# A change to a kernel

A Trainium2 kernel in raw Bass. Each change is traced through the code before it is run; then its result is given, and at the end why.

## The inputs

From the reference program:

~~~python
D_MODEL = 1024
BATCH = 1
SEQ = 512
DEPTH = 2
GRID_W = 64
CTX_LEN = 256
HEAD_DIM = 64
N_HEADS_TOTAL = D_MODEL // HEAD_DIM
A_HEADS = N_HEADS_TOTAL // 2
A_KV_HEADS = A_HEADS // 4
A_REP = A_HEADS // A_KV_HEADS
B_HEADS = N_HEADS_TOTAL // 4
C_HEADS = N_HEADS_TOTAL // 4
DIFF_DIM = HEAD_DIM // 2
WIN_H_MAX = 8
WIN_W = 16
Q_BLOCK = 128
FFN_DIM = ((8 * D_MODEL // 3 + 127) // 128) * 128
ROPE_THETA = 10000.0
EPS = 1e-6
IN_SIZES = (A_HEADS * HEAD_DIM, A_KV_HEADS * HEAD_DIM, A_KV_HEADS * HEAD_DIM,
            B_HEADS * HEAD_DIM, B_HEADS * HEAD_DIM, B_HEADS * HEAD_DIM,
            C_HEADS * HEAD_DIM, C_HEADS * HEAD_DIM, C_HEADS * HEAD_DIM)
IN_COLS = A_HEADS * HEAD_DIM + 2 * A_KV_HEADS * HEAD_DIM + 3 * B_HEADS * HEAD_DIM + 3 * C_HEADS * HEAD_DIM
CHUNK = 64
QBLOCK = 128
MIX_WIDTH = D_MODEL
CONV_WIDTH = MIX_WIDTH // 4
CONV_K = 3
ATT_WIDTH = (MIX_WIDTH - CONV_WIDTH) // 2
DSA_HEADS = ATT_WIDTH // HEAD_DIM
ROPE_DIM = HEAD_DIM // 4
def setup_inputs(seed=0):
    out = dict(first_inputs(seed))
    for name, value in second_inputs(seed + 1).items():
        if name != "x":
            out[name + "_2"] = value
    return out
def setup_inputs(seed=0):
    import zlib
    import numpy as np
    out = dict(_drawn_inputs(seed))
    spreads = {}
    factors = {'b_ada': 3.048,
     'g_norm1': 8.0,
     'gq_a': 8.0,
     'gk_a': 8.0,
     'gq_b': 8.0,
     'gk_b': 8.0,
     'rpb_b': 8.0,
     'gq_c': 8.0,
     'gk_c': 8.0,
     'lambda_q1': 8.0,
     'lambda_k1': 8.0,
     'lambda_q2': 8.0,
     'lambda_k2': 6.825,
     'g_subln': 21.672,
     'g_norm2': 8.0,
     'conv_b': 8.0,
     'rel_bias_2': 3.241}
    for name, (base, spread) in spreads.items():
        noise = np.random.default_rng([zlib.crc32(name.encode()), seed]).standard_normal(out[name].shape)
        drawn = base * np.exp(spread * noise) if base else spread * noise
        out[name] = __import__('jax').numpy.asarray(drawn.astype(out[name].dtype))
    for name, factor in factors.items():
        out[name] = (out[name] * factor).astype(out[name].dtype)
    return out
~~~

## The kernel

This version passes the check below. Parts that the changes do not touch are left out, as marked.

~~~python
import math
from contextlib import ExitStack
import numpy as np
import concourse.bass as bass
from concourse import mybir
F32 = mybir.dt.float32
F32R = mybir.dt.float32r
I32 = mybir.dt.int32
ALU = mybir.AluOpType
ACT = mybir.ActivationFunctionType
AX = mybir.AxisListType
P = 128
D = 1024
KT = D // P
SEQ = 512
CTX = 256
MEM = 256
DEPTH = 2
GRID_W = 64
HEAD = 64
# ... lines 21 to 23 left out
FT = FFN // P
# ... lines 25 to 116 left out
            add(("mix_in", l), "w_in_2", l, 0, KT, tile["pieces"])
# ... lines 118 to 125 left out
        for step in ffn_steps(GROUPS_2, 1):
# ... lines 127 to 148 left out
GROUPS_2 = [(0, 8), (8, 8), (16, 8), (24, 8)]
# ... lines 150 to 181 left out
    before = [m for m in range(j) if m % 2 == j % 2 and ("blk" in tiles[m] or is_value(tiles[m]))]
# ... lines 183 to 194 left out
CHUNKS, IDS = weight_chunks()
# ... lines 196 to 208 left out
def build(nc, A, out, counts):
# ... lines 210 to 215 left out
    def mark(name, key, by=1):
        totals[name] = totals.get(name, 0) + by
        assert (name, key) not in marked, (name, key)
        marked.add((name, key))
        counts[name, key] = totals[name]
        return sems[name], by
    def at(name, key):
        if strict:
            return sems[name], counts[name, key]
        return sems[name], counts.get((name, key), 1)
    marked = set()
    strict = bool(counts)
    with ctx:
        def sb(name, shape, dt=F32, where=ctx):
            return where.enter_context(nc.sbuf_tensor(name, shape, dt))
        sb("align", [P, 96])
        XT = sb("x_t", [P, KT, SEQ])
        CT = sb("ctx_t", [P, KT, CTX])
        HH = sb("h_hi", [P, KT, SEQ], F32R)
# ... lines 235 to 241 left out
        PACK = sb("const_sb", [P, 8 * P + 64 + 2 + 6 + 1])
# ... lines 243 to 250 left out
        EPSC = sb("eps_cols", [P, 4])
# ... lines 252 to 259 left out
        TOK = sb("tok_stats", [P, 11, 4])
        WARM = sb("table_warm", [P, 16])
        PS = ctx.enter_context(nc.psum_tensor("psum", [P, 8, 512], F32))
        IDENT, FLIP, BLK64, BLK32, PAIR, HALF_D, HALF_I, CAUSAL = (PACK[:, i * P:(i + 1) * P] for i in range(8))
# ... lines 264 to 314 left out
        DMASK = sb("sel_mask", [P, 4, SEQ], where=ph)
# ... lines 316 to 319 left out
        ROPE2 = sb("rope_2", [P, 4, SEQ], where=ph)
        BNS = sb("slice_stats", [P, 4, KT, 6], where=ph)
        TOKMV = sb("mean_var", [P, 4, 2], where=ph)
# ... lines 323 to 334 left out
        OUTS = sb("out_nat", [P, 4, D], where=ph)
# ... lines 336 to 342 left out
        for name in ("w_hi", "w_lo", "w_used", "consts_in", "lam_in", "rows_in", "first_rows_in", "gains_in", "x_in", "ctx_in", "mem_in",
                     "bias_in", "rel_in", "rope_in", "tab_in", "bias2_in", "pad_written", "rel_written", "rel_flipped", "zeroed", "x_ready", "first_turned", "first_used", "ada_rows", "ada_turned", "ada_taken", "v_turned", "mem_hi_made", "mem_lo_made", "turned", "turned_taken", "param_step", "param_act",
                     "ada_done", "sq_ready", "sum_step", "stat_done", "tok_step", "tok_var", "tok_std", "tok_rstd", "tok_mean", "rstd_spread", "mean_spread",
                     "ln_turned", "ln_stat", "norm_step", "norm_mid", "h_hi", "h_lo", "h_lo_pool",
                     "lin_done", "raw_copied", "raw_squared", "v_copied", "blk_done", "blk_std", "qk_step",
                     "rot_done", "rope_step", "scores_done", "bias_step", "neg_max", "exp_done", "mix_step", "sum_recip", "recip_turned", "recip_copied",
# ... lines 349 to 356 stand in the diff
                     "conv_b": A["conv_b"].rearrange("l (r p) -> (l r) p", p=P),
                     "conv_w_2": A["conv_w_2"].rearrange("l t (r p) -> (l t r) p", p=P),
                     "c": A["c"].rearrange("b (r p) -> (b r) p", p=P),
                     "c_ctx": A["c_ctx"].rearrange("(r p) -> r p", p=P)}
        FIRST_ROWS = ("c", "c_ctx", "b_ada", "g_norm1", "g_norm2")
        def row_pieces(name):
            c0, n = PCOL[name]
            view = ROW_VIEWS[name] if name in ROW_VIEWS else A[name].rearrange("l (r p) -> (l r) p", p=P)
# ... lines 365 to 373 left out
        def _(sp):
            def rest_of_rows():
                for name in PCOL:
                    if name not in FIRST_ROWS + ("gains",):
                        for a, to, view in row_pieces(name):
                            sp.dma_start(to, view).then_inc(*mark("rows_in", (name, a), 16))
                for i, name in enumerate(("lambda_q1", "lambda_k1", "lambda_q2", "lambda_k2")):
                    for l in range(DEPTH):
                        sp.dma_start(LAMV[:, l, i, :], A[name][l:l + 1, :].broadcast_to([P, 32])).then_inc(
# ... lines 383 to 385 left out
            for i in range(4):
                if i == 3:
                    sp.wait_ge(*at("turned", "first_rows"))
                    rest_of_rows()
                w = A["w_ada"][0, :, i * 4 * P:(i + 1) * 4 * P].rearrange("(k p) n -> p k n", p=P)
                sp.dma_start(WA[:, i, :, :], w).then_inc(*mark(f"ada_in{i}", "first", 16))
            def table(l, n):
                if n == 0:
                    if l == 0:
                        sp.wait_ge(*at("first_used", ADA_FIRST - 1))
                    else:
                        sp.wait_ge(*at("h_hi", (("n1", "c", l), 0)))
                if n < 4:
                    sp.dma_start(ROPE[:, n, :], A["const_rope"][:, n, :]).then_inc(*mark("rope_in", (l, n), 16))
                    return
                if (l, n) == (0, 4):
                    sp.wait_ge(*at("pad_written", "rpb"))
# ... lines 403 to 410 left out
            for c, (name, layer, k0, nk, pieces) in enumerate(CHUNKS):
                if c - 1 in tables:
                    table(*tables[c - 1])
                if c == rel[6]:
                    sp.wait_ge(*at("zeroed", "rows"))
                    sp.dma_start(RELR[:, 127:127 + REL_SIZE], A["rel_reversed"].rearrange("l h r -> (l h) r")).then_inc(
                        *mark("rel_in", "last", 16))
                if c == rel[20]:
                    sp.wait_ge(*at("zeroed", "rel"))
                    sp.dma_start(REL_PAD[:, :], RELR[:, :]).then_inc(*mark("rel_written", "last", 16))
                if c >= NRAW:
                    sp.wait_ge(*at("w_used" if CHUNKS[c - NRAW][0] == "w_ada" else "w_lo", c - NRAW))
                if name == "w_out":
                    src = pieces[0][2]
                    w = A[name][layer, :, src:src + P]
                    for half in range(2):
                        sp.dma_start(RAW[64 * half:64 * half + 64, c % NRAW, 0:4, :],
                                     w[256 * half:256 * half + 256, :].rearrange("(k p) n -> p k n", p=64)).then_inc(
                                         *mark(f"w_loaded{c % NRAW}", (c, half), 16))
                    sp.dma_start(RAW[:, c % NRAW, 4:KT, :], w[512:D, :].rearrange("(k p) n -> p k n", p=P)).then_inc(
                        *mark(f"w_loaded{c % NRAW}", c, 16))
                    continue
                if name == "w_ada":
                    src = pieces[0][2]
                    w = A[name][layer, k0 * P:(k0 + nk) * P, src:src + 4 * P].rearrange("(k p) n -> p k n", p=P)
                    sp.dma_start(wide(RAW[:, c % NRAW]), w).then_inc(*mark(f"w_loaded{c % NRAW}", c, 16))
                    continue
                for n, (dst, width, src) in enumerate(pieces):
                    w = A[name][layer, k0 * P:(k0 + nk) * P, src:src + width].rearrange("(k p) n -> p k n", p=P)
# ... lines 440 to 450 stand in the diff
        def tok(S):
            return TOK[:, RMS.index(S), 0:TOKENS[S[1]] // P]
        LN_MEAN, LN_VAR, LN_STD, LN_SHIFT = (TOK[:, len(RMS) + i, :] for i in range(4))
# ... lines 454 to 461 left out
        def ln_bank(S):
            return 0 if S[0] == "ln3" else 4
        def ln_stat_bank(S, k):
            return ln_bank(S) + 1 + 2 * (k % 2)
        def lo_on_pool(S, k):
            return S[0] in ("ln2", "ln3") and k % 4 != 3
# ... lines 468 to 654 left out
        def _(pool):
# ... lines 656 to 663 left out
            def short_conv(l):
                for m in range(2):
                    cb, cc, ch = (QK2[:, 13 + 2 * i + m, :] for i in range(3))
                    tap_of = QK2[:, 4, :]
                    for i in range(3):
                        pool.wait_ge(*at("raw_copied", (("mix_in", l), 8 + 2 * i + m)))
                    own("cv_step", (l, m, "u"), nc.gpsimd.tensor_tensor(cc, cc, ch, ALU.mult))
                    own("cv_step", (l, m, 2), nc.gpsimd.tensor_scalar(ch, cc, prm("conv_w_2", l * 6 + 4 + m), None, ALU.mult))
                    pool.wait_ge(*at("idx_relu", (l, len(INDEX_STEPS) - 1)))
                    for back, tap in ((1, 1), (2, 0)):
                        own("cv_step", (l, m, tap, "scaled"), nc.gpsimd.tensor_scalar(
                            tap_of, cc, prm("conv_w_2", l * 6 + 2 * tap + m), None, ALU.mult))
                        own("cv_step", (l, m, tap), nc.gpsimd.tensor_tensor(ch[:, back:SEQ], ch[:, back:SEQ],
                                                                          tap_of[:, 0:SEQ - back], ALU.add))
                    own("cv_step", (l, m, "y"), nc.gpsimd.tensor_tensor(ch, ch, cb, ALU.mult))
            for c, (name, _, _, nk, _) in enumerate(CHUNKS):
                if c in norms:
                    S = norms[c]
                    for k in range(KT):
                        if lo_on_pool(S, k):
                            pool.wait_ge(*at("x_ready", (S, k)))
                            nc.gpsimd.tensor_tensor(HL[:, k, :], XT[:, k, :], HH[:, k, :].bitcast(F32),
                                                    ALU.subtract).then_inc(*mark("h_lo_pool", (S, k)))
                for l in range(DEPTH):
# ... lines 688 to 691 left out
                pool.wait_ge(*at("w_hi", c))
                step = 2 if name in ("w_in", "w_in_2") else 4 if c in IDS["ffn", "c", 0] and nk == KT else nk
                for k in range(0, nk, step):
# ... lines 695 to 700 stand in the diff
                for k in range(nk):
                    if k == 4 and amid is not None:
                        amid()
                    if ready is not None:
                        pe.wait_ge(*ready(k))
                    if normed is not None:
                        pe.wait_ge(*at("h_lo_pool" if lo_on_pool(normed, k) else "h_lo", (normed, k)))
                    for n, (a, b) in enumerate(((0, 0), (0, 1), (1, 0))):
# ... lines 709 to 720 left out
            def first_tiles(cs, T, normed):
                ws = [weights(c) for c in cs[:2]]
                for k in range(KT):
                    pe.wait_ge(*at("h_hi", (normed, k)))
# ... lines 725 to 728 left out
                    pe.wait_ge(*at("h_lo_pool" if lo_on_pool(normed, k) else "h_lo", (normed, k)))
# ... lines 730 to 744 left out
            def keep_busy(n, bank):
                for _ in range(n):
                    pe.matmul(PS[:, bank, :], IDENT, PACK[:, 0:4 * P], start=True, stop=True)
# ... lines 748 to 770 left out
            def spread(S):
                pe.wait_ge(*at("tok_rstd", S))
                tok_rows(7, tok(S)).then_inc(*mark("rstd_spread", S))
                if S != ("n1", "c", 0):
                    keep_busy(2, 6 if S[0] == "n1" else 3)
            def ln_turn(ln, S, first, k):
# ... lines 777 to 782 stand in the diff
            def aux_bank_free(S, tiles, j):
                p = aux_before(tiles, j)
                if p is not None:
                    pe.wait_ge(*at("v_copied" if is_value(tiles[p]) else "blk_std", (S, p)))
            def turn_values(S, j, T):
                for t in range(T // P):
                    m = pe.transpose(PS[:, 4 + j % 2, t * P:(t + 1) * P], SQ[j % 2][:, t * P:(t + 1) * P], IDENT)
                m.then_inc(*mark("v_turned", (S, j)))
            def ada_product(bank, w, nk, done, j, last):
                for k in range(nk):
                    g = 32 * (k + done) % P
                    m = pe.matmul(PS[g:g + 2, bank, :], SILU[:, j + k, :], w(k), start=j + k < 4, stop=j + k >= last - 4)
# ... lines 795 to 848 left out
            def out_ready(att):
# ... lines 850 to 1025 left out
            def layer_norm(S, R, first, mem_tiles=None):
                b = ln_bank(S)
                if mem_tiles is not None:
                    mem_tiles([0], lambda: ln_turn(S, R, first, KT - 1))
                    mem_tiles([1])
                else:
                    keep_busy(1, b)
                    ln_turn(S, R, first, KT - 1)
                    keep_busy(3, b)
                pe.wait_ge(*at("tok_rstd", S))
                tok_rows(b + 2, LN_STD).then_inc(*mark("rstd_spread", S))
                pe.wait_ge(*at("tok_mean", S))
# ... lines 1038 to 1044 stand in the diff
                ada_turn(FIRST_ROW, lambda n: PS[:, 4, 8 * b + 2 * n:8 * b + 2 * n + 2]).then_inc(*mark("first_turned", b))
            pe.wait_ge(*at("consts_in", "pack"))
            pe.wait_ge(*at("first_rows_in", "last"))
            pe.wait_ge(*at("zeroed", "prows"))
            pe.transpose(PS[:, 3, 0:P], PROWS[:, 0, :], IDENT)
            pe.transpose(PS[:, 3, P:2 * P], PROWS[:, PCOL["c"][0] // P, :], IDENT).then_inc(*mark("turned", "first_rows"))
# ... lines 1051 to 1053 left out
            def first_block(b):
                pe.wait_ge(*at(f"ada_in{b}", "first"))
# ... lines 1056 to 1070 left out
            def late_params():
                pe.wait_ge(*at("rows_in", "rel_const"))
                pe.wait_ge(*at("gains_in", "last"))
# ... lines 1074 to 1076 left out
            for l in range(DEPTH):
# ... lines 1078 to 1099 left out
                def turn_mem():
                    pe.wait_ge(*at("mem_in", "last"))
# ... lines 1102 to 1108 left out
            for l in range(DEPTH):
                def logits(step, half):
# ... lines 1111 to 1118 left out
                    for n in index_logits(step, half):
                        t, h = INDEX_STEPS[n]
                        if n == 0:
                            pe.wait_ge(*at("rope_step", (("mix_in", l), 2, "sum")))
                            pe.wait_ge(*at("v_copied", (("mix_in", l), 3)))
# ... lines 1124 to 1132 left out
                project(("mix_in", l), mixer_tiles(), IDS["mix_in", l], SEQ, {0: HALF_D, 2: HALF_I},
                        ("ln3", l - 1) if l else None, logits, None if l else lambda k: at("h_lo", ("x", k)))
                att = attention_plan_2(l)
                S, n = ("mix_in", l), len(mixer_tiles())
# ... lines 1137 to 1158 left out
                    tile_t(IDS["mem_q", l][n], PS[:, lin_bank(n), 0:SEQ], H, SEQ, normed=None if n else ("ln1", l))
                att = attention_plan_3(l)
                attend(att, before=[at("raw_copied", (("mem_q", l), KT - 1))], before_turn=[at("v_copied", (kv, 2 * KT - 1))])
# ... lines 1162 to 1175 stand in the diff
                nk = CHUNKS[c][3]
                act.wait_ge(*at(f"w_loaded{c % NRAW}", c))
                if c >= NSPLIT:
                    act.wait_ge(*at("w_used", c - NSPLIT))
                nc.scalar.activation(WH[:, c % NSPLIT, 0:nk, :], RAW[:, c % NRAW, 0:nk, :], ACT.Copy).then_inc(
                    *mark("w_hi", c))
            def gain_rows():
                for l in range(DEPTH):
                    for i, name in enumerate(GAINS):
                        c = PCOL["gains"][0] + l * len(GAINS) + i
                        w = A[name].shape[1]
                        to = PROWS[c % P:c % P + 1, c // P, :].rearrange("p (r w) -> p r w", w=w)
                        act.dma_start(to, A[name][l:l + 1, :].unsqueeze(1).broadcast_to([1, P // w, w])).then_inc(
                            *mark("gains_in", "last" if (l, i) == (DEPTH - 1, len(GAINS) - 1) else (name, l), 16))
# ... lines 1190 to 1206 left out
            def rms_std(S):
                act.wait_ge(*at("stat_done", S))
                nc.scalar.activation(tok(S), rms_sums(S), ACT.Sqrt, bias=EPSC[:, 0:1]).then_inc(
                    *mark("tok_std", S))
            def norm(S, T, bias, first):
                split_beside_norm(first)
                for k in range(KT):
                    act.wait_ge(*at("norm_mid", (S, k)))
                    nc.scalar.activation(HH[:, k, 0:T], TMP[k % 2][:, 0:T], ACT.Identity, bias=bias(k)).then_inc(
                        *mark("h_hi", (S, k)))
            def project(S, tiles, cs, T, dst, off, beside=lambda i, half: None):
                n = len(tiles)
                for i in range(n + 1):
                    beside(i - 1, 0)
                    if i < n:
# ... lines 1222 to 1234 left out
                        nc.scalar.activation(to, ps, ACT.Copy, scale=t.get("scale", 1.0)).then_inc(
                            *mark("raw_copied", (S, i)))
                    j = i - 1
                    if 0 <= j < n and "blk" in tiles[j]:
# ... lines 1239 to 1241 left out
                        nc.scalar.activation(TMP[j % 2][:, 0:T], PS[:, 4 + j % 2, 0:T], ACT.Sqrt,
                                             bias=EPSC[:, 0:1], scale=1.0 / (64, 32)[tiles[j]["blk"]]).then_inc(
# ... lines 1244 to 1273 left out
            def attend(att, beside=None):
# ... lines 1275 to 1287 left out
                for i in range(len(steps) + 5):
                    if S[0] == "att2" and CONV_AT <= i < CONV_AT + 2:
                        m = i - CONV_AT
                        act.wait_ge(*at("cv_step", (S[1], m, "y")))
                        nc.scalar.activation(HH[:, m, :], QK2[:, 17 + m, :], ACT.Copy).then_inc(*mark("cv_hi", (S[1], m)))
                    for block in ada_last(S, i - 1):
# ... lines 1294 to 1296 left out
                        nc.scalar.activation(AROW[:, :], PS[:, 7, :], ACT.Copy).then_inc(*mark("ada_rows", block))
# ... lines 1298 to 1317 left out
                    for o in spread_at(att, i):
                        act.wait_ge(*at("sub_taken", (S, groups[o]["bank"])))
                        nc.scalar.activation(sub_stats(att, o), sub_stats(att, o), ACT.Sqrt, bias=EPSC[:, 0:1],
                                             scale=1.0 / HEAD).then_inc(*mark("sub_std", (S, o)))
# ... lines 1322 to 1324 left out
                    if o is not None:
# ... lines 1326 to 1332 left out
                        nc.scalar.activation(recip_rows(att, n), PS[:, turn_bank(b), 0:n], ACT.Copy).then_inc(
                            *mark("recip_copied", (S, b)))
                    o = att["ends"].get(i - 2)
                    if o is not None:
# ... lines 1337 to 1339 left out
                        else:
                            nc.scalar.activation(att_out(att, o, HH), att_scaled(att), ACT.Copy).then_inc(
                                *mark("o_hi", (S, o)))
                    for o in spread_at(att, i - 1):
                        act.wait_ge(*at("sub_normed", (S, groups[o]["spread_bank"])))
                        nc.scalar.activation(att_out(att, o, HH), diff_out(att, o), ACT.Copy).then_inc(
# ... lines 1346 to 1348 left out
                if beside is not None:
                    for i in range(len(steps) + 5, len(steps) + 7):
                        beside(i)
# ... lines 1352 to 1357 stand in the diff
                downs = {}
                steps = ffn_steps(groups, parts)
                for n, step in enumerate(steps):
# ... lines 1361 to 1366 left out
                def hidden_hi(q):
# ... lines 1368 to 1371 left out
                    nc.scalar.activation(GH[:, g % 2, j, 0:T], mid(MG, q, T), ACT.Copy).then_inc(
                        *mark("hid_hi", (S, q)))
                up = 0
                for n, step in enumerate(steps):
                    split_ahead(cs[n])
                    if step[0] == "down":
                        if S == ("ffn", "x", DEPTH - 1) and step[1] == 1 and 2 <= step[2] < 6:
# ... lines 1379 to 1384 stand in the diff
                    if q >= mids(T):
                        act.wait_ge(*at("hid_lo", (S, q - mids(T))))
                    if parts == 2:
                        i = part * FT + q
                        nc.scalar.activation(mid((MU, MG)[part], q, T), PS[:, lin_bank(up), 0:T], ACT.Identity,
                                             bias=prm("conv_b", l * 2 * FT + i),
                                             scale=prm("conv_w", l * 6 * FT + 2 * FT + i)).then_inc(
# ... lines 1392 to 1409 left out
            def layer_norm(S, cs=None, evict=None, first=None):
                if first is not None:
                    split_beside_norm(first)
                if cs is not None:
                    split_ahead(cs[0])
                    split_ahead(cs[1])
                act.wait_ge(*at("tok_var", S))
                nc.scalar.activation(LN_STD, TOKMV[:, :, 1], ACT.Sqrt, bias=EPSC[:, 1:2]).then_inc(*mark("tok_std", S))
                if cs is not None:
                    evict(0)
                name = S[0]
                for k in range(KT):
                    if cs is not None:
                        split_ahead(cs[k + 2])
# ... lines 1424 to 1432 stand in the diff
            act.wait_ge(*at("zeroed", "prows"))
            pieces = [piece for name in FIRST_ROWS for piece in row_pieces(name)]
            for n, (a, to, view) in enumerate(pieces):
                act.dma_start(to, view).then_inc(*mark("first_rows_in", "last" if n == len(pieces) - 1 else a, 16))
            for i in range(6):
                src = A["x"][0, i * P:(i + 1) * P, :] if i < 4 else A["ctx"][0, (i - 4) * P:(i - 3) * P, :]
                act.dma_start(XN[:, i, :], src).then_inc(*mark("x_in" if i < 4 else "ctx_in", i, 16))
            act.wait_ge(*at("zeroed", "rpb"))
            act.dma_start(RPBR[:, 48:79], A["rpb_b"].rearrange("l h a b -> (l h a) b")).then_inc(*mark("bias_in", "rpb", 16))
# ... lines 1442 to 1447 left out
            def first_row(b):
# ... lines 1449 to 1451 left out
                nc.scalar.activation(FIRST_ROW, PS[:, 4 + b, :], ACT.Copy).then_inc(*mark("ada_rows", (0, b)))
# ... lines 1453 to 1469 left out
            for l in range(DEPTH):
                for s in ("c", "x"):
# ... lines 1472 to 1474 left out
                    if (s, l) == ("c", 0):
                        act.wait_ge(*at("bias_in", "rpb"))
                        act.dma_start(RPB_PAD, RPBR[:, :].unsqueeze(1).broadcast_to([120, 64, P])).then_inc(
# ... lines 1478 to 1489 left out
                for s in streams(l):
                    norm(("n2", s, l), TOKENS[s], lambda k: MOD[:, l, 24 + k, int(s == "c"):int(s == "c") + 1],
                         IDS["ffn", s, l][0])
                    if l == DEPTH - 1:
                        act.wait_ge(*at("h_lo", (("n2", s, l), KT - 1)))
                        for i in range(2):
                            act.dma_start(MEMN[:, i, :], A["mem_2"][0, i * P:(i + 1) * P, :]).then_inc(
                                *mark("mem_in", "last" if i else 0, 16))
                        act.dma_start(POSI, A["positions_2"][0:1, :].broadcast_to([P, SEQ])).then_inc(
# ... lines 1499 to 1501 left out
            for l in range(DEPTH):
                if l == 0:
                    act.wait_ge(*at("rel_written", "last"))
# ... lines 1505 to 1514 left out
                project(("mix_in", l), mixer_tiles(), IDS["mix_in", l], SEQ, QK2, 0, beside)
                attend(attention_plan_2(l))
                kv = ("mem_kv", l)
                act.wait_ge(*at("cv_lo", (l, 1)))
                nc.scalar.activation(MH[:, :, :], CT[:, :, :], ACT.Copy).then_inc(*mark("mem_hi_made", l))
                out_proj(("mix_out", l), IDS["mix_out", l], SEQ, XT, ln=("ln1", l))
                def evict(n):
# ... lines 1522 to 1524 left out
                    nc.scalar.activation(MK[:, n, :] if n < KT else SQ[n % 2][:, 0:MEM], PS[:, lin_bank(n), 0:MEM],
                                         ACT.Copy).then_inc(*mark("raw_copied", (kv, n)))
                layer_norm(("ln1", l), IDS[kv], evict)
# ... lines 1528 to 1531 left out
                for n in range(KT):
                    split_ahead(IDS["mem_q", l][n])
                    act.wait_ge(*at("w_used", IDS["mem_q", l][n]))
                    nc.scalar.activation(MQ[:, n, :], PS[:, lin_bank(n), :], ACT.Copy, scale=1.0 / 16).then_inc(
                        *mark("raw_copied", (("mem_q", l), n)))
# ... lines 1537 to 1553 stand in the diff
                ins.then_inc(*mark(name, key))
                dve.wait_ge(*at(name, key))
            def lo(name, key, out_ap, full, hi):
# ... lines 1557 to 1564 left out
            def rms_rstd(S):
                dve.wait_ge(*at("tok_std", S))
# ... lines 1567 to 1575 left out
            def norm(S, src, T, gain, bias):
                dve.wait_ge(*at("rstd_spread", S))
                for k in range(KT + 1):
                    if k < KT:
                        if k >= 2:
                            dve.wait_ge(*at("h_lo", (S, k - 2)))
                        nc.vector.scalar_tensor_tensor(TMP[k % 2][:, 0:T], src[:, k, 0:T], gain(k), PS[:, 7, 0:T],
                                                       ALU.mult, ALU.mult).then_inc(*mark("norm_mid", (S, k)))
                    if k:
                        j = k - 1
                        dve.wait_ge(*at("h_hi", (S, j)))
                        nc.vector.scalar_tensor_tensor(HL[:, j, 0:T], TMP[j % 2][:, 0:T], bias(j),
                                                       HH[:, j, 0:T].bitcast(F32), ALU.add, ALU.subtract).then_inc(
                                                           *mark("h_lo", (S, j)))
            def project(S, tiles, cs, T, dst, off, tables, v_dst, beside=lambda i, half: None):
                n = len(tiles)
                rotated = []
                for i in range(n + 2):
                    beside(i - 1, 0)
                    j = i - 1
                    if 0 <= j < n and "blk" in tiles[j]:
# ... lines 1597 to 1602 left out
                        nc.vector.scalar_tensor_tensor(q, q, HG[:, S[2], t["gain"]:t["gain"] + 1], r, ALU.mult,
                                                       ALU.mult).then_inc(*mark("qk_step", (S, j, "norm")))
                    j = i - 2
                    if 0 <= j < n and tiles[j]["kind"] == "qk" and tiles[j]["rope"] is not None:
# ... lines 1607 to 1611 left out
                        if prev:
                            dve.wait_ge(*at("rope_step", (S, prev[-1], "sum")))
# ... lines 1614 to 1618 left out
                        own("rope_step", (S, j, "cos"), nc.vector.tensor_tensor(q, q, tables[:, t["rope"], 0:T], ALU.mult))
                        nc.vector.tensor_tensor(q, q, r, ALU.add).then_inc(*mark("rope_step", (S, j, "sum")))
# ... lines 1621 to 1797 left out
            def ffn(S, cs, T, l, groups, parts, x, gate, rms=None, ln=None, first=None, before_last=None):
                total = sum(n for _, n in groups)
                place = [(g, j) for g, (_, n) in enumerate(groups) for j in range(n)]
                def product(q):
                    if parts == 2:
                        dve.wait_ge(*at("silu_ready", (S, q)))
                        nc.vector.tensor_tensor(mid(MG, q, T), mid(MG, q, T), mid(MU, q, T),
                                                ALU.mult).then_inc(*mark("prod_ready", (S, q)))
                    else:
# ... lines 1807 to 1809 left out
                        nc.vector.tensor_tensor(mid(MG, q, T), mid(MU, q, T), mid(MU, q, T),
                                                ALU.mult).then_inc(*mark("prod_ready", (S, q)))
# ... lines 1812 to 1816 left out
                for n, step in enumerate(ffn_steps(groups, parts)):
# ... lines 1818 to 1833 left out
                    if S == ("ffn", "x", 0) and up == 14:
                        dve.wait_ge(*at("rel_in", "last"))
# ... lines 1836 to 1838 left out
                    if parts == 2:
# ... lines 1840 to 1845 left out
                        nc.vector.scalar_tensor_tensor(
                            m[:, 0:T - 1], ps[:, 1:T], prm("conv_w", i + 4 * FT), m[:, 0:T - 1],
                            ALU.mult, ALU.add).then_inc(*mark("conv_step", (S, up, "after")))
# ... lines 1849 to 1857 left out
                    else:
                        product(q)
                        if q >= 1:
                            hidden_lo(q - 1)
# ... lines 1862 to 1869 stand in the diff
                    m = nc.vector.bn_aggr(TOKMV[:, t, :], BNS[:, t, :, :].rearrange("p k c -> p (k c)"))
                    m.then_inc(*mark("tok_var", S if t == 3 else (S, t)))
# ... lines 1872 to 1880 stand in the diff
                for k in range(KT):
                    own("norm_step", (S, k), nc.vector.tensor_tensor(XT[:, k, :], XT[:, k, :], PS[:, b + 2, :], ALU.mult))
                    if k == 0:
                        dve.wait_ge(*at("mean_spread", S))
                    nc.vector.tensor_tensor(XT[:, k, :], XT[:, k, :], PS[:, b + 3, :], ALU.subtract).then_inc(
                        *mark("norm_mid", (S, k)))
                    if k >= 2:
                        low(k - 2)
                low(KT - 2)
                low(KT - 1)
# ... lines 1891 to 1893 left out
            nc.vector.memset(EPSC[:, 0:1], EPS).then_inc(*mark("zeroed", "eps"))
            nc.vector.memset(EPSC[:, 1:2], LN_EPS).then_inc(*mark("zeroed", "ln_eps"))
# ... lines 1896 to 1911 left out
            def lam_sums():
                prod = WORK[:, 2048 + 2 * P:2048 + 3 * P].rearrange("p (l a d) -> p l a d", l=2, a=2)
                dve.wait_ge(*at("lam_in", "last"))
# ... lines 1915 to 1920 left out
            def lam_ends():
                dve.wait_ge(*at("param_act", "lam_exp"))
                for l in range(DEPTH):
# ... lines 1924 to 1928 left out
                    nc.vector.tensor_scalar(HG[:, l, 6:7], prm("gains", l * len(GAINS) + 6), 1.0 - lam_init, None,
                                            ALU.mult).then_inc(*mark("param_step", ("g_sub", l)))
# ... lines 1931 to 1934 left out
            def gain_mod(l, a, b):
                for w, name in enumerate(("g_norm1", "g_norm2")):
                    if not a <= 8 + 24 * w < b:
                        continue
                    for s in range(2):
                        nc.vector.scalar_tensor_tensor(GMOD[:, l, w, s, :], MOD[:, l, 8 + 24 * w:16 + 24 * w, s], 1.0,
                                                       prm_range(name, l * KT, KT), ALU.add, ALU.mult).then_inc(
# ... lines 1942 to 1954 left out
            for l in range(DEPTH):
# ... lines 1956 to 1984 left out
                for s in streams(l):
# ... lines 1986 to 1989 left out
                    ffn(("ffn", s, l), IDS["ffn", s, l], TOKENS[s], l, GROUPS_1, 2, x,
                        lambda k: MOD[:, l, 40 + k, si:si + 1], rms=("n1", s, l + 1) if l + 1 < DEPTH else None,
                        first="x" if l == DEPTH - 1 else None, before_last=turn_mem if l == DEPTH - 1 else None)
            for l in range(DEPTH):
                def beside(step, half):
                    if 2 <= step < 5 and half == 0:
# ... lines 1996 to 2000 left out
                        nc.vector.tensor_tensor(TBK[:, 2 * pair:2 * pair + 2, P:2 * P], ps[:, :, P:2 * P],
                                                CAUSAL.unsqueeze(1).broadcast_to([P, 2, P]), ALU.add).then_inc(
                                                    *mark("bias_step", ("rel", l, pair)))
                    if step == INDEX_FIRST and half == 0:
                        dve.wait_ge(*at("v_copied", (("mix_in", l), 3)))
                        own("idx_step", (l, "weights"), nc.vector.tensor_scalar(IW[:, :, :], DV[:, :, 64:72], 8.0 ** -0.5,
                                                                               None, ALU.mult))
                    for n in index_logits(step, half):
# ... lines 2009 to 2018 left out
                        if h == 7:
                            last = DMASK[:, t, t * P:nk]
# ... lines 2021 to 2030 left out
                    if step == 2 and half == 0:
                        nc.vector.tensor_copy(DMASK[:, 0, 0:P], CAUSAL).then_inc(*mark("bias_step", ("first", l)))
                project(("mix_in", l), mixer_tiles(), IDS["mix_in", l], SEQ, QK2, 0, ROPE2,
# ... lines 2034 to 2037 left out
                out_proj(("mix_out", l), IDS["mix_out", l], SEQ, XT, lambda k: None, ln=("ln1", l))
                layer_norm(("ln1", l))
# ... lines 2040 to 2042 left out
                                          PS[:, 4 + n % 2, 0:MEM].rearrange("p (t c) -> p t c", c=P)).then_inc(
                                              *mark("v_copied", (("mem_kv", l), n)))
                attend(attention_plan_3(l))
# ... lines 2046 to 2052 stand in the diff
        'ln1_b_2', 'w_mq_2', 'w_mkv_2', 'w_mo_2', 'ln2_g_2', 'ln2_b_2', 'w_ff1_2', 'w_ff2_2', 'ln3_g_2', 'ln3_b_2']
def kernel(**inputs):
    import numpy as _np
# ... lines 2056 to 2073 left out
~~~

## The check

Each version is built for the chip and then run in the instruction-level simulator with its race detector on. The run must end, and the outputs must be finite and agree with the reference within bounds. A version can fail by a data race, a semaphore race, a deadlock, NaN or inf, wrong values, a read of memory that it has not written, or a refusal by the build. The simulator fills memory that was never written with NaN and refuses most reads of bytes that still belong to an earlier tile.

## Change 1, to the kernel above

~~~diff
--- before.py
+++ after.py
@@ -349,8 +349,17 @@
                      "group_turned", "pt_copied_act", "pt_copied_dve", "pv_done", "o_step", "o_squared", "sub_sum", "sub_taken", "sub_rstd", "sub_spread",
                      "sub_std", "sub_normed", "o_hi", "o_lo", "resid", "mid_ready", "conv_step", "silu_ready", "prod_ready", "hid_hi",
                      "hid_lo", "down_done", "trig_step", "trig_act", "idx_done", "idx_relu", "idx_step",
-                     "cv_step", "cv_hi", "cv_lo", "out_turned", "out_copied", "out_stored"):
+                     "cv_step", "cv_hi", "cv_lo", "rows_out_in", "slice_copied", "out_normed", "out_gained", "out_ready", "out_ready_pool", "out_stored"):
             sem(name)
+        ROWS_OUT = [ROPE2[:, 2 * i:2 * i + 2, :].rearrange("p a c -> p (a c)") for i in range(2)]
+        LAST = ("ln3", DEPTH - 1)
+        ADD_ON_POOL = (0, 2, 4, 6)
+        def out_piece(u):
+            t, c = u // 2, SEQ * (u % 2)
+            return OUTS[:, t, c:c + SEQ]
+        def row_piece(i, u):
+            c = SEQ * (u % 2)
+            return ROWS_OUT[i][:, c:c + SEQ]
         block = ctx.enter_context(nc.Block())
         ROW_VIEWS = {"b_ada": A["b_ada"].rearrange("l (r p) -> (l r) p", p=P),
                      "conv_w": A["conv_w"].rearrange("l t (r p) -> (l t r) p", p=P),
@@ -440,11 +449,15 @@
                     key = c if n == len(pieces) - 1 else (c, n)
                     sp.dma_start(RAW[:, c % NRAW, 0:nk, dst:dst + width], w).then_inc(
                         *mark(f"w_loaded{c % NRAW}", key, 16))
+            for u in range(8):
+                sp.wait_ge(*at("out_ready_pool" if u in ADD_ON_POOL else "out_ready", u))
+                t, c = u // 2, SEQ * (u % 2)
+                sp.dma_start(out[0, t * P:(t + 1) * P, c:c + SEQ], out_piece(u)).then_inc(*mark("out_stored", u, 16))
+            sp.wait_ge(*at("out_stored", 7))
         def mids(T):
             return 3 * SEQ // T
         def mid(M, q, T):
             return M[:, :, :].rearrange("p r c -> p (r c)").rearrange("p (q t) -> p q t", t=T)[:, q % mids(T), :]
-        OUT_BANK = (0, 7, 4, 1, 5, 2, 6, 3)
         def lin_bank(i):
             return i % 4
         RMS = [(kind, s, l) for l in range(DEPTH) for kind in ("n1", "n2") for s in streams(l if kind == "n2" else 0)]
@@ -695,6 +708,9 @@
                     m = nc.gpsimd.tensor_tensor(WL[:, c % NSPLIT, k:k + step, :], RAW[:, c % NRAW, k:k + step, :],
                                                 WH[:, c % NSPLIT, k:k + step, :].bitcast(F32), ALU.subtract)
                 m.then_inc(*mark("w_lo", c))
+            for u in ADD_ON_POOL:
+                pool.wait_ge(*at("out_gained", u))
+                nc.gpsimd.tensor_tensor(out_piece(u), out_piece(u), row_piece(1, u), ALU.add).then_inc(*mark("out_ready_pool", u))
         @block.tensor
         def _(pe):
             def product(out_ap, lhs, rhs, nk, normed=None, amid=None, ready=None):
@@ -777,6 +793,8 @@
                 pe.wait_ge(*at("resid", (S, first + k)))
                 if k >= 2:
                     pe.wait_ge(*at("ln_stat", (ln, k - 2, 3)))
+                    if ln == LAST:
+                        pe.wait_ge(*at("slice_copied", k - 2))
                 for t in range(4):
                     m = pe.transpose(PS[:, ln_stat_bank(ln, k), t * P:(t + 1) * P], XT[:, k, t * P:(t + 1) * P], IDENT)
                 m.then_inc(*mark("ln_turned", (ln, k)))
@@ -1038,7 +1056,7 @@
                 tok_rows(b + 3, LN_SHIFT).then_inc(*mark("mean_spread", S))
                 if mem_tiles is not None:
                     mem_tiles([2, 3])
-                elif S != ("ln3", DEPTH - 1):
+                else:
                     keep_busy(2, b)
             def first_turn(b):
                 pe.wait_ge(*at("ada_rows", (0, b)))
@@ -1162,14 +1180,10 @@
                 out_proj(("mem_out", l), IDS["mem_out", l], SEQ, att, ("ln2", l))
                 layer_norm(("ln2", l), ("mem_out", l), 0)
                 ffn(("ff", l), IDS["ff", l], SEQ, GROUPS_2, 1, ("ln2", l), ("ln3", l))
-                layer_norm(("ln3", l), ("ff", l), KT * (len(GROUPS_2) - 1))
-            for i in (0, 2, 4, 6, 1, 3, 5, 7):
-                for k in range(4):
-                    if i < 2:
-                        pe.wait_ge(*at("x_ready", (("ln3", DEPTH - 1), 4 * i + k)))
-                    m = pe.transpose(PS[:, OUT_BANK[i], k * P:(k + 1) * P], XT[:, 4 * (i % 2) + k, i // 2 * P:(i // 2 + 1) * P],
-                                     IDENT)
-                m.then_inc(*mark("out_turned", i))
+                if ("ln3", l) != LAST:
+                    layer_norm(("ln3", l), ("ff", l), KT * (len(GROUPS_2) - 1))
+            keep_busy(1, ln_bank(LAST))
+            ln_turn(LAST, ("ff", DEPTH - 1), KT * (len(GROUPS_2) - 1), KT - 1)
         @block.scalar
         def _(act):
             def split(c):
@@ -1352,6 +1366,10 @@
             def sine(i):
                 act.wait_ge(*at("trig_step", (i, "max")))
                 nc.scalar.activation(ROPE2[:, i, :], ROPE2[:, i, :], ACT.Sin).then_inc(*mark("trig_act", i))
+            def slice_out(n):
+                act.wait_ge(*at("ln_turned", (LAST, n)))
+                nc.scalar.activation(OUTS[:, :, n * P:(n + 1) * P], PS[:, ln_stat_bank(LAST, n), :].rearrange("p (t c) -> p t c", c=P),
+                                     ACT.Copy).then_inc(*mark("slice_copied", n))
             def ffn(S, cs, T, l, groups, parts, x, rms=None, ln=None, first=None):
                 total = sum(n for _, n in groups)
                 place = [(g, j) for g, (_, n) in enumerate(groups) for j in range(n)]
@@ -1379,6 +1397,8 @@
                             sine(step[2] - 2)
                         if step[1] == len(groups) - 1:
                             beside_residual(S, step[1] * KT, step[2], T, x, rms, ln, first)
+                            if ln == LAST and step[2]:
+                                slice_out(step[2] - 1)
                         continue
                     q, part = up // parts, up % parts
                     act.wait_ge(*at("w_used", cs[n]))
@@ -1424,9 +1444,8 @@
                         evict(k + 1)
                     act.wait_ge(*at("norm_mid", (S, k)))
                     b, g = prm(name + "_b_2", S[1] * KT + k), prm(name + "_g_2", S[1] * KT + k)
-                    if S != ("ln3", DEPTH - 1):
-                        nc.scalar.activation(HH[:, k, :], XT[:, k, :], ACT.Identity, bias=b, scale=g).then_inc(
-                            *mark("h_hi", (S, k)))
+                    nc.scalar.activation(HH[:, k, :], XT[:, k, :], ACT.Identity, bias=b, scale=g).then_inc(
+                        *mark("h_hi", (S, k)))
                     nc.scalar.activation(XT[:, k, :], XT[:, k, :], ACT.Identity, bias=b, scale=g).then_inc(
                         *mark("x_ready", (S, k)))
             act.dma_start(PACK[:, :], A["const_pack"]).then_inc(*mark("consts_in", "pack", 16))
@@ -1537,17 +1556,23 @@
                 attend(attention_plan_3(l))
                 out_proj(("mem_out", l), IDS["mem_out", l], SEQ, XT, ln=("ln2", l))
                 layer_norm(("ln2", l), first=IDS["ff", l][0])
+                if l == DEPTH - 1:
+                    act.wait_ge(*at("rope_step", (("mix_in", l), 7, "sum")))
+                    for i, name in enumerate(("ln3_g_2", "ln3_b_2")):
+                        act.dma_start(ROWS_OUT[i], A[name][l:l + 1, :].broadcast_to([P, D])).then_inc(
+                            *mark("rows_out_in", "last" if i else 0, 16))
                 ffn(("ff", l), IDS["ff", l], SEQ, l, GROUPS_2, 1, XT, ln=("ln3", l))
-                layer_norm(("ln3", l), first=IDS["mix_in", l + 1][0] if l + 1 < DEPTH else None)
-            for i in (0, 2, 4, 6, 1, 3, 5, 7):
-                act.wait_ge(*at("out_turned", i))
-                nc.scalar.activation(OUTS[:, i // 2, 512 * (i % 2):512 * (i % 2) + 512], PS[:, OUT_BANK[i], :], ACT.Copy).then_inc(
-                    *mark("out_copied", i))
-                if i % 2:
-                    act.wait_ge(*at("out_copied", i))
-                    act.dma_start(out[0, i // 2 * P:(i // 2 + 1) * P, :], OUTS[:, i // 2, :]).then_inc(
-                        *mark("out_stored", i, 16))
-            act.wait_ge(*at("out_stored", 7))
+                if ("ln3", l) != LAST:
+                    layer_norm(("ln3", l), first=IDS["mix_in", l + 1][0])
+            slice_out(KT - 1)
+            act.wait_ge(*at("tok_var", LAST))
+            nc.scalar.activation(LN_STD, TOKMV[:, :, 1], ACT.Sqrt, bias=EPSC[:, 1:2]).then_inc(*mark("tok_std", LAST))
+            act.wait_ge(*at("slice_copied", KT - 1))
+            act.wait_ge(*at("tok_mean", LAST))
+            for u in range(8):
+                t = u // 2
+                nc.scalar.activation(out_piece(u), out_piece(u), ACT.Identity, bias=LN_SHIFT[:, t:t + 1],
+                                     scale=LN_STD[:, t:t + 1]).then_inc(*mark("out_normed", u))
         @block.vector
         def _(dve):
             def own(name, key, ins):
@@ -1862,8 +1887,7 @@
                         if q == total - 1:
                             hidden_lo(q)
                     up += 1
-            def layer_norm(S):
-                b = ln_bank(S)
+            def token_stats(S):
                 ln_slice(S, KT - 1)
                 dve.wait_ge(*at("ln_stat", (S, KT - 1, 3)))
                 for t in range(4):
@@ -1872,9 +1896,12 @@
                 dve.wait_ge(*at("tok_var", S))
                 dve.wait_ge(*at("tok_std", S))
                 own("tok_rstd", S, nc.vector.reciprocal(LN_STD, LN_STD))
+            def layer_norm(S):
+                b = ln_bank(S)
+                token_stats(S)
                 nc.vector.tensor_tensor(LN_SHIFT, TOKMV[:, :, 0], LN_STD, ALU.mult).then_inc(*mark("tok_mean", S))
                 def low(k):
-                    if S != ("ln3", DEPTH - 1) and not lo_on_pool(S, k):
+                    if not lo_on_pool(S, k):
                         dve.wait_ge(*at("x_ready", (S, k)))
                         lo("h_lo", (S, k), HL[:, k, :], XT[:, k, :], HH[:, k, :])
                 dve.wait_ge(*at("rstd_spread", S))
@@ -2046,7 +2073,19 @@
                 out_proj(("mem_out", l), IDS["mem_out", l], SEQ, XT, lambda k: None, ln=("ln2", l))
                 layer_norm(("ln2", l))
                 ffn(("ff", l), IDS["ff", l], SEQ, l, GROUPS_2, 1, XT, lambda k: None, ln=("ln3", l))
-                layer_norm(("ln3", l))
+                if ("ln3", l) != LAST:
+                    layer_norm(("ln3", l))
+            token_stats(LAST)
+            nc.vector.scalar_tensor_tensor(LN_SHIFT, TOKMV[:, :, 0], -1.0, LN_STD, ALU.mult, ALU.mult).then_inc(
+                *mark("tok_mean", LAST))
+            dve.wait_ge(*at("rows_out_in", "last"))
+            for u in range(8):
+                dve.wait_ge(*at("out_normed", u))
+                nc.vector.tensor_tensor(out_piece(u), out_piece(u), row_piece(0, u), ALU.mult).then_inc(*mark("out_gained", u))
+                if u not in ADD_ON_POOL:
+                    dve.wait_ge(*at("out_gained", u))
+                    nc.vector.tensor_tensor(out_piece(u), out_piece(u), row_piece(1, u), ALU.add).then_inc(
+                        *mark("out_ready", u))
 _INS = ['x', 'c', 'ctx', 'c_ctx', 'w_ada', 'b_ada', 'g_norm1', 'w_in', 'gq_a', 'gk_a', 'gq_b', 'gk_b', 'rpb_b', 'gq_c',
         'gk_c', 'lambda_q1', 'lambda_k1', 'lambda_q2', 'lambda_k2', 'g_subln', 'w_out', 'g_norm2', 'w_up', 'conv_w',
         'conv_b', 'w_down', 'mem_2', 'positions_2', 'w_in_2', 'conv_w_2', 'rel_bias_2', 'w_mix_out_2', 'ln1_g_2',
~~~

### Trace

1. Diff hunks, in order.
- Semaphores: `out_turned` and `out_copied` go; `rows_out_in`, `slice_copied`, `out_normed`, `out_gained`, `out_ready` and `out_ready_pool` come. `ROWS_OUT` views ROPE2 as two [P, 1024] rows. `out_piece` is a 512-column half of OUTS.
- SP: eight stores, then the final `out_stored` wait. `OUT_BANK` goes.
- Pool: four adds after the chunk loop.
- PE: `ln_turn` also waits for `slice_copied`. The last `layer_norm` and the output transposes go, leaving one `keep_busy` and one `ln_turn`.
- ACT: `slice_out`, two row DMAs, final square root, eight scale-and-shift passes.
- DVE: `token_stats` is split out, negated shift, gain multiplies, odd adds.

2. Index mapping. `ln_turn` transposes `XT[:, k, t*P:(t+1)*P]` into columns t*128 of the bank, so partitions become tokens and columns become features. `slice_out(n)` reads the bank as (t, c) and writes `OUTS[:, :, n*P:(n+1)*P]`. For n=0 that is features 0..127 of all four token tiles, for n=4 512..639, for n=7 896..1023. Both sides are [128,4,128]. Every OUTS element is written once before scaling.

3. Arithmetic. The square root gives std and `token_stats` makes it 1/std. LN_SHIFT = (mean * -1) * rstd. ACT gives x*rstd - mean*rstd, then gain multiplies and bias adds. XT is now left unnormalized, but the removed transposes were the printed consumers of the normalized value. The old form scaled by `g` and `b` per feature partition; features now lie along the free dimension, so a broadcast row is the right operand. The values agree.

4. Banks of LAST. `ln_bank` is 0, so even k uses bank 1 and odd k bank 3. Could PE overwrite a bank before ACT has copied it? `ln_turn` for k=2 waits for `slice_copied` 0 (value 1), k=4 for value 3, k=7 for slice 5 (value 6). `ln_stat` (k-2, 3) covers the DVE reader. Both readers precede the overwrite.

5. Do ACT and DVE read one bank together? `slice_out` waits only for `ln_turned`. The body of `ln_slice` is left out, but it is unchanged and cannot wait for the new `slice_copied`. The body of `beside_residual` is also left out. Nothing printed orders the two reads. The Trainium skill's PSUM page says that ScalarE and VectorE reads of one bank and quadrant at the same time raise `PSUM_COLLISION` on silicon, reads against reads included. Both only read and PE's writes are fenced, so no byte changes under either. Whether the simulator's detector reports a read against a read is not shown. This is the open risk.

6. Can the new ACT wait close a cycle? In the last down group at step k=1, ACT waits for `ln_turned` 0; at k=4 for 3; at k=7 for 6. The explicit final turn is only k=7, so turns 0..6 lie inside the ffn; their exact position is left out. A turn needs `resid` from DVE, which follows PE's previous down product. `split_ahead(cs[n])` stands before ACT's wait, so the step's split comes first. At turn k-1 PE needs slice k-3, which ACT issued at its step k-2. Final turn 7 needs slice 5, issued at step 6. These edges run forward.

7. The tail chain. PE turns slice 7. ACT copies it and waits for `tok_var`. DVE `token_stats` needs `ln_turned` 7, not the ACT copy, and then waits for `tok_std`. ACT issues the square root before waiting for `tok_mean`. DVE's reciprocal goes through `own`, which waits for completion before the shift reads it. No loop.

8. ACT's in-place passes read OUTS bytes that ACT wrote. `act.wait_ge(*at("slice_copied", KT - 1))` demands all eight increments, value 8. `tok_mean` covers LN_STD and LN_SHIFT, since the reciprocal completed before it.

9. ROPE2 reuse. The 4*512 floats form two rows of 1024. The DMAs follow `rope_step` of tile 7. Whether tile 7 is the last rotated tile is in left-out code. If a later one exists, the ACT stream has meanwhile passed the attentions and the last `ln2`, whose `norm_mid` comes from DVE after all its projection work; VectorE is strict FIFO. The sines belong to the earlier x ffn. The rows are not written under a reader.

10. Row arrival. Two DMAs increment `rows_out_in` by 16 each, and "last" is 32, reachable only when both have landed. DVE waits for it before u=0. Pool reads row 1 after `out_gained` u, which follows that DVE wait, so its order is transitive.

11. Split of the adds. `out_gained` u has value u+1. Pool u=0,2,4,6 waits for 1,3,5,7. DVE waits for its own 2,4,6,8 before the odd adds. While Pool adds piece 0, DVE works on piece 1 at columns 512..1023, disjoint. All operands are fp32 SBUF starting at partition 0, legal for Pool and outside the two-quadrant hazard.

12. Stores. SP alternates `out_ready_pool` 1..4 and `out_ready` 1..4, each semaphore fed by one engine. Each store is [128,512] on both sides, and `(t, c)` covers every half once. The final wait is 8*16=128, so all stores have landed; no partial count is used.

13. Removed waits. `x_ready`, `norm_mid`, `rstd_spread` and `mean_spread` for LAST lose both producers and printed waiters together. PE no longer reads LN_STD there. `keep_busy(1, 0)` stood before turn 7 already.

14. Earlier use of OUTS. It is now written during the last ffn. Its allocation is printed with `where=ph`, but neighbouring allocations are left out. No printed line gives those bytes another owner. The four extra semaphore names cause no printed limit to be exceeded.

15. Weighing. Values, counts and write orders all hold. The riskiest new access is `slice_out` beside the DVE statistics read: the `slice_copied` wait in `ln_turn` closes the write side, while the read-read bank overlap stays open and would be a data-race report if the detector counts it. With no unordered write found, the forecast is a pass, with that as the main doubt.

Verdict before the run: it passes the check (chance of passing: 66 in 100).

### Result

The version failed with a data race.

~~~text
PsumBankConflict: PSUM bank conflict (core 0): Activation READ(psum) and the earlier DVE READ(psum) both use PSUM bank 1, partitions 0-31, and nothing orders them: the earlier instruction is DVE instruction #2847 and engine Activation is only synchronized with DVE instructions through #2843.
Prior Instruction I-35683 : DVE BNStats out=[dt.float32@slice_stats_set+144:[[192, 128], [1, 6]]] in=[dt.float32@psum_set+896:[[4096, 128], [1, 128]]]  update:S[ln_stat]++1
Current Instruction I-29800 : ACT Activation wait:S[ln_turned]>=41 out=[dt.float32@out_nat_set:[[4096, 128], [1024, 4], [1, 128]]] in=[dt.float32@psum_set+512:[[4096, 128], [1, 512]], 0, 1, 0] func=ActivationFunctionType.Copy  update:S[slice_copied]++1
~~~

## Trying a fix

Step 5 found this. ACT's `slice_out(0)` passes `ln_turned` 41 and reads bank 1 while DVE's fourth BNStats, #2847, is unordered; ACT is synchronized only through #2843. `slice_out` must also wait for `ln_stat` (LAST, n, 3), which orders the two bank readers.

~~~diff
--- before.py
+++ after.py
@@ -1369,4 +1369,5 @@
             def slice_out(n):
                 act.wait_ge(*at("ln_turned", (LAST, n)))
+                act.wait_ge(*at("ln_stat", (LAST, n, 3)))
                 nc.scalar.activation(OUTS[:, :, n * P:(n + 1) * P], PS[:, ln_stat_bank(LAST, n), :].rearrange("p (t c) -> p t c", c=P),
                                      ACT.Copy).then_inc(*mark("slice_copied", n))
~~~

The wait places every ACT copy, slices 0 to 7, after DVE's last read of that slice; `ln_turn` still fences PE's overwrite. A new cycle is possible if DVE reaches slice k-1 only after work ACT issues past step k. That is unlikely, since `token_stats` leaves only slice 7 for after the ffn and the step's split precedes the wait. A fault hidden in the unexecuted tail is the larger doubt. Chance of passing: 82 in 100.

The patched version passed the check.

The pass confirms that the added `ln_stat` wait orders the two readers without a deadlock and that no second fault shows in the tail; the patched version was not run on a chip. The patch cures the fault. It gives up the overlap of ACT's copy with DVE's statistics of the same slice, and it keeps the `ln_turned` wait. The body of `ln_slice` and DVE's statistics for slices 0 to 6 stand in left-out lines, so the forecast that no cycle closes could not be read from the printed code; the run that ended bears it out.

## Why change 1 failed

The deciding rule is the Trainium skill's PSUM page: two different engines on one bank and 32-partition quadrant must be kept apart, reads against reads included. Before the change no ACT read of these turned slices is printed, and PE's `ln_stat` wait kept the next turn behind DVE.

A run on a chip can be harmed when the two reads overlap in time: that page measured ScalarE-read with VectorE-read collisions as error 1004 with mostly wrong data in the colliding readers. This kernel's own collision on a chip is not run.

The trace in hindsight. Step 5 went wrong. It found the pair and cited the page, then said "Both only read and PE's writes are fenced, so no byte changes under either" and left the detector's view open. The cited warning says reads against reads included and colliding readers mostly get wrong data, so fenced writes do not make the pair safe. `slice_out` waits for `ln_turned` only, while `ln_turn` shows by `at("ln_stat", (ln, k - 2, 3))` that DVE reads each bank; that was reason to forecast a failure, with the left-out body of `beside_residual` and the detector's view of two reads as the doubts.

Step 15 named the open overlap again but let "no unordered write found" decide, which turned a missing order into a mere doubt. Step 4 shows PE's overwrite fenced, which says nothing of two readers. Step 9 holds: the printed ROPE2 reads of the projection are DVE instructions, ACT's wait for the last `ln2`'s `norm_mid` comes after them in DVE's order, and the patched version keeps those DMAs unchanged. Steps 6 and 7 found no cycle under the `ln_turned` wait; in the patched version ACT waits for DVE's statistics as well, and it ran to the end.

To carry over. When a change adds one engine's read or write of a PSUM bank and 32-partition quadrant that another engine also accesses, look for an order between the two, by one wait or a chain of waits. A shared wait on the producing matmul or transpose does not order two readers, and two engines' reads of one bank and quadrant at the same time collide.
